# A change to a kernel

A Trainium2 kernel in Tile. Each change is traced through the code before it is run; then its result is given, and at the end why.

## The inputs

From the reference program:

~~~python
D_MODEL = 1024
BATCH = 1
SEQ = 1024
DEPTH = 2
DEC_BATCH = 1
DEC_SEQ = 64
PAST_LEN = 128
CHUNK = 64
N_A = DEPTH // 2
N_B = DEPTH - N_A
RMS_EPS = 1e-5
RW_HEAD = 64
RW_HEADS = D_MODEL // RW_HEAD
D_DECAY_LORA = 64
D_AAA_LORA = 64
D_GATE_LORA = 160
LNX_EPS = 64e-5
HEAD_DIM = 64
N_Q_HEADS = D_MODEL // HEAD_DIM
N_KV_HEADS = 4
GROUP = N_Q_HEADS // N_KV_HEADS
WINDOW = 128
WIN_CHUNKS = WINDOW // CHUNK
ROT_DIM = HEAD_DIM // 4
ROPE_THETA = 500000.0
ATTN_SCALE = 1.0 / math.sqrt(HEAD_DIM)
NEG_INF = -1e30
D_FF = ((8 * D_MODEL // 3 + 255) // 256) * 256
kernel_name = "yoco_rwkv7_swa_sink_stream_step"
_drawn_inputs = setup_inputs
def setup_inputs(seed: int = 0) -> dict:
    key = jax.random.key(seed)
    ks = iter(jax.random.split(key, 48))
    nrm = lambda shape, scale: jax.random.normal(next(ks), shape, jnp.float32) * scale
    gain = lambda shape: 1.0 + nrm(shape, 0.02)
    D = D_MODEL
    KVW = N_KV_HEADS * HEAD_DIM
    QW = N_Q_HEADS * HEAD_DIM
    return {
        "x_prompt": nrm((BATCH, SEQ, D), 1.0),
        "x_sample": nrm((DEC_BATCH, DEC_SEQ, D), 1.0),
        "state_wkv": nrm((N_A, DEC_BATCH, RW_HEADS, RW_HEAD, RW_HEAD), 0.5),
        "state_shift": nrm((N_A, DEC_BATCH, D), 1.0),
        "cache_k": nrm((DEC_BATCH, WINDOW, N_KV_HEADS, HEAD_DIM), 1.0),
        "cache_v": nrm((DEC_BATCH, WINDOW, N_KV_HEADS, HEAD_DIM), 1.0),
        "norm_mix": gain((DEPTH, D)),
        "norm_ffn": gain((DEPTH, D)),
        "rw_mu": jax.random.uniform(next(ks), (N_A, 6, D), jnp.float32),
        "rw_w_rkv": nrm((N_A, 3, D, D), D ** -0.5),
        "rw_w0": -1.5 + nrm((N_A, D), 1.0),
        "rw_w1": nrm((N_A, D, D_DECAY_LORA), D ** -0.5),
        "rw_w2": nrm((N_A, D_DECAY_LORA, D), 0.1 * D_DECAY_LORA ** -0.5),
        "rw_a0": nrm((N_A, D), 0.1),
        "rw_a1": nrm((N_A, D, D_AAA_LORA), D ** -0.5),
        "rw_a2": nrm((N_A, D_AAA_LORA, D), 0.5 * D_AAA_LORA ** -0.5),
        "rw_g1": nrm((N_A, D, D_GATE_LORA), D ** -0.5),
        "rw_g2": nrm((N_A, D_GATE_LORA, D), D_GATE_LORA ** -0.5),
        "rw_k_k": 0.85 + nrm((N_A, D), 0.02),
        "rw_k_a": gain((N_A, D)),
        "rw_r_k": nrm((N_A, RW_HEADS, RW_HEAD), 0.1),
        "rw_lnx_w": gain((N_A, D)),
        "rw_lnx_b": nrm((N_A, D), 0.02),
        "rw_w_o": nrm((N_A, D, D), D ** -0.5),
        "kv_norm": gain((D,)),
        "w_kv": nrm((D, 2 * KVW), D ** -0.5),
        "b_kv": nrm((2 * KVW,), 0.02),
        "w_q": nrm((N_B, D, QW), D ** -0.5),
        "b_q": nrm((N_B, QW), 0.02),
        "attn_sinks": nrm((N_B, N_KV_HEADS, GROUP), 1.0),
        "w_o": nrm((N_B, QW, D), QW ** -0.5),
        "b_o": nrm((N_B, D), 0.02),
        "ffn_w_in": nrm((DEPTH, D, 2 * D_FF), D ** -0.5),
        "ffn_w_out": nrm((DEPTH, D_FF, D), D_FF ** -0.5),
        "norm_final": gain((D,)),
    }
def setup_inputs(seed=0):
    import zlib
    import numpy as np
    out = dict(_drawn_inputs(seed))
    spreads = {}
    factors = {'norm_ffn': 2.966,
     'rw_w1': 6.173,
     'rw_w2': 5.738,
     'rw_k_k': 30.844,
     'rw_lnx_w': 4.653,
     'rw_lnx_b': 4.156,
     'kv_norm': 8.184,
     'b_kv': 8.128,
     'b_q': 8.0,
     'attn_sinks': 64.0,
     'b_o': 16.154,
     'norm_final': 23.221}
    for name, (base, spread) in spreads.items():
        noise = np.random.default_rng([zlib.crc32(name.encode()), seed]).standard_normal(out[name].shape)
        drawn = base * np.exp(spread * noise) if base else spread * noise
        out[name] = __import__('jax').numpy.asarray(drawn.astype(out[name].dtype))
    for name, factor in factors.items():
        out[name] = (out[name] * factor).astype(out[name].dtype)
    return out
~~~

## The kernel

This version passes the check below. Parts that the changes do not touch are left out, as marked.

~~~python
import math
from collections import deque, namedtuple
from contextlib import ExitStack
import concourse.bass as bass
import concourse.tile as tile
from concourse import mybir
from concourse._compat import with_exitstack
F32 = mybir.dt.float32
F32R = mybir.dt.float32r
AF = mybir.ActivationFunctionType
ALU = mybir.AluOpType
AX = mybir.AxisListType
PSUM = bass.MemoryType.PSUM
DRAM = bass.MemoryType.DRAM
EM05 = math.exp(-0.5)
LNX_EPS = 64e-5
def bc(ap, n):
    return ap.unsqueeze(len(ap.shape)).broadcast_to(list(ap.shape) + [n])
def mid(ap, n):
    return ap.unsqueeze(1).broadcast_to([ap.shape[0], n] + list(ap.shape[1:]))
class Two:
    def __init__(self, tc):
        self.tc, self.pe = tc, 0
    def at(self, pe, rest):
        self.pe, self.tc.cur_priority = int(pe * 1000000), int(rest * 1000000)
    def __enter__(self):
        self.rest, self.tc.cur_priority = self.tc.cur_priority, self.pe
    def __exit__(self, *a):
        self.pe, self.tc.cur_priority = self.tc.cur_priority, self.rest
        return False
class Rwkv:
    def __init__(self, tc, sb, ps, cst, scr):
        self.tc, self.nc, self.sb, self.ps, self.c, self.scr = tc, tc.nc, sb, ps, cst, scr
        self.n = 0
        self.two = Two(tc)
    def t(self, shape, tag, bufs=1, dt=F32):
        self.n += 1
        return self.sb.tile(shape, dt, name=f"r_{tag}_{self.n}", tag=tag, bufs=bufs)
    def p(self, shape, tag, bufs):
        self.n += 1
        return self.ps.tile(shape, F32, name=f"p_{tag}_{self.n}", tag=tag, bufs=bufs)
    def pp(self):
        return self.p([128, 512], "rp", 2)
    def pc(self):
        return self.p([128, 512], "rc", 2)
    def mm(self, *a, **k):
        with self.two:
            self.nc.tensor.matmul(*a, **k)
    def tr(self, *a):
        with self.two:
            self.nc.tensor.transpose(*a)
    def tmp(self, n=64):
        return self.t([128, 8, 65], "rt", 3)[:, :, :n]
    def start(self):
        nc = self.nc
        self.W = self.sb.tile([128, 8, 64], F32, name="W", tag="W", bufs=1)
        nc.gpsimd.memset(self.W, 0.0)
    def prep(self, ch):
        nc, c = self.nc, self.c
        V, S, G = nc.vector, nc.scalar, nc.gpsimd
        r = self.t([128, 8, 64], "r_r")
        k = self.t([128, 8, 64], "r_k")
        a = self.t([128, 8, 64], "r_a")
        s = self.t([128, 8, 64], "r_s", 2)
        flat = lambda x: x.rearrange("p a b -> p (a b)")
        for x, n in ((s, "s"), (k, "k"), (a, "a"), (r, "r")):
            nc.sync.dma_start(flat(x), self.scr[n][ch])
        kkr, sq = self.tmp(), self.tmp()
        G.tensor_tensor(out=kkr, in0=k, in1=bc(c["k_k"], 64), op=ALU.mult)
        S.activation(sq, kkr, AF.Square)
        pn = self.pp()[0:64, 0:16].rearrange("p (par j) -> p par j", par=2)
        for j in range(8):
            self.mm(pn[:, :, j], lhsT=sq[:, j, :], rhs=c["bd"][:, 0:128:64], start=True, stop=True)
        n4 = self.t([128, 32], "n4")
        for q in range(4):
# ... lines 76 to 78 left out
        V.reciprocal(out=n4, in_=n4)
        nl = self.t([128, 32], "nl", 3)
        V.transpose(out=nl, in_=n4)
        IP, P = s, self.tmp(65)
# ... lines 83 to 85 left out
        S.activation(IP, s, AF.Exp, scale=-1.0)
        PC = self.t([128, 8], "PC", 3)
        V.tensor_copy(PC, P[:, :, 63])
        AR = self.t([128, 8, 2, 64], "AR", 3)
        BK = self.t([128, 8, 2, 64], "BK")
        V.tensor_tensor(out=AR[:, :, 1, :], in0=r, in1=P, op=ALU.mult)
        kp = self.t([128, 8, 64], "rkr")
        V.scalar_tensor_tensor(out=kp, in0=a, scalar=-1.0, in1=bc(c["k_a"], 64), op0=ALU.add, op1=ALU.mult)
        V.scalar_tensor_tensor(out=kp, in0=kp, scalar=1.0, in1=k, op0=ALU.add, op1=ALU.mult)
        V.tensor_tensor(out=BK[:, :, 1, :], in0=kp, in1=IP, op=ALU.mult)
        V.tensor_tensor(out=a, in0=a, in1=kkr, op=ALU.mult)
        V.tensor_tensor(out=BK[:, :, 0, :], in0=a, in1=IP, op=ALU.mult)
        V.scalar_tensor_tensor(out=AR[:, :, 0, :], in0=kkr, scalar=-1.0, in1=Pex, op0=ALU.mult, op1=ALU.mult)
        G.tensor_tensor(out=kp, in0=kp, in1=r, op=ALU.mult)
        G.tensor_tensor(out=kp, in0=kp, in1=bc(c["r_k"], 64), op=ALU.mult)
        X = self.t([128, 16, 128], "G", 2)
        flat2 = lambda x: x.rearrange("p a b -> p (a b)")
        for g in range(2):
            ps = [self.pp().rearrange("p (a b) -> p a b", a=4) for _ in range(2)]
            for i in range(4):
                for par in range(2):
                    h = slice(64 * par, 64 * par + 64)
                    self.mm(ps[par][:, i, :], lhsT=flat2(BK[h, 4 * g + i]), rhs=flat2(AR[h, 4 * g + i]), start=True, stop=True)
            for par in range(2):
                V.tensor_tensor(out=X[:, 8 * par + 4 * g:8 * par + 4 * g + 4, :], in0=ps[par], in1=mid(c["mask"], 4), op=ALU.mult)
        vf = self.t([128, 8, 64], "vf", 3)
        nc.sync.dma_start(flat(vf), self.scr["v"][ch])
        pb = self.pp()
        self.mm(pb, lhsT=c["bd"], rhs=flat(kp), start=True, stop=True)
        V.tensor_tensor(out=flat(vf), in0=pb, in1=flat(vf), op=ALU.mult)
        return dict(AR=AR, BK=BK, X=X, PC=PC, vf=vf, nl=nl)
    def prep2(self, d):
        nc = self.nc
        V, S = nc.vector, nc.scalar
        AR, X = d["AR"], d["X"]
        d["W"] = self.inverse(X, d["nl"])
        Xh = X.rearrange("p (par j) t -> p j par t", par=2)
        V.tensor_copy(Xh[0:64, :, 0, 0:64], AR[0:64, :, 0, :])
        S.copy(Xh[0:64, :, 1, 0:64], AR[64:128, :, 0, :])
        flat2 = lambda x: x.rearrange("p a b -> p (a b)")
        BT = d["BT"] = self.t([128, 16, 64], "BT")
        ps = [self.pp().rearrange("p (a b) -> p a b", a=8) for _ in range(2)]
        for i in range(8):
            for par in range(2):
                h = slice(64 * par, 64 * par + 64)
                self.tr(ps[par][:, i, :], flat2(d["BK"][h, i]), self.c["id"][h, h])
        for par in range(2):
            S.copy(BT[:, 8 * par:8 * par + 8, :], ps[par])
    def inverse(self, X, nl):
        nc, c = self.nc, self.c
        V, S, G = nc.vector, nc.scalar, nc.gpsimd
        W = self.W
        Xh = X.rearrange("p (par j) t -> p j par t", par=2)
        st = self.t([128, 1024], "f4", 2)
        for q in range(4):
            d = 32 * (q % 2)
            src = Xh[d:d + 32, :, q // 2, d:d + 32].rearrange("p j t -> p t j").unsqueeze(2).broadcast_to([32, 32, 4, 8])
            S.copy(st[32 * q:32 * q + 32].rearrange("p (t g j) -> p t g j", g=4, j=8), src)
        N12 = self.t([128, 8, 32], "in12")
        S.copy(N12[0:32], Xh[0:32, :, 0, 32:64])
        S.copy(N12[64:96], Xh[0:32, :, 1, 32:64])
        NL = self.t([128, 1024], "f4", 2)
        V.transpose(out=NL, in_=st)
        NL = NL.rearrange("p (a b) -> p a b", a=32)
        V.tensor_tensor(out=NL, in0=NL, in1=mid(nl, 32), op=ALU.mult)
        one = NL.rearrange("p a b -> p (a b)")[:, 32:1024:66]
        ev = NL.rearrange("p (a two) b -> p a two b", two=2)
        Z = self.t([128, 1024], "f4", 2).rearrange("p (h c r b) -> p h c r b", h=2, c=4, r=4)
        tm = Z.rearrange("p h c r b -> p (h c r b)")[:, 0:512].rearrange("p (a b) -> p a b", b=32)
        V.tensor_tensor(out=tm, in0=bc(one, 32), in1=ev[:, :, 0, :], op=ALU.mult)
        V.tensor_tensor(out=ev[:, :, 1, :], in0=ev[:, :, 1, :], in1=tm, op=ALU.add)
# ... lines 157 to 170 left out
        XL = Z[:, :, 0]
        q4 = lambda x: x.rearrange("p h r (q f) -> p h (r q) f", f=4)[:, :, :, 0:2]
        V.tensor_copy(q4(XL), q4(Z[:, :, 3]))
        xe = XL.rearrange("p h r (a two) -> p h r a two", two=2)
        tm = Z[:, :, 1, :, 0:16]
        V.tensor_tensor(out=tm, in0=xe[:, :, :, :, 1], in1=one.unsqueeze(1).unsqueeze(1).broadcast_to([128, 2, 4, 16]), op=ALU.mult)
        V.tensor_tensor(out=xe[:, :, :, :, 0], in0=xe[:, :, :, :, 0], in1=tm, op=ALU.add)
        D3 = self.t([128, 3, 8, 32], "ixd")
        XD, WD, QT = D3[:, 0], D3[:, 1], D3[:, 2]
        for h in range(2):
            XO = Z[:, h, 1].rearrange("p a b -> p (a b)")
            V.transpose(out=XO, in_=XL[:, h].rearrange("p a b -> p (a b)"))
        for h in range(2):
            XO = Z[:, h, 1].rearrange("p a b -> p (a b)").rearrange("p (r g j) -> p j r g", r=4, g=4)
            V.tensor_copy(WD.rearrange("p j (r h g) -> p h j r g", r=4, h=2)[:, h], XO)
        V.transpose(out=XD.rearrange("p a b -> p (a b)"), in_=WD.rearrange("p a b -> p (a b)"))
# ... lines 187 to 190 left out
        ps = self.pc()[:, 0:256].rearrange("p (a b) -> p a b", a=8)
        for j in range(8):
            for lo in (0, 64):
                self.mm(ps[lo + 32:lo + 64, j, :], lhsT=N12[lo:lo + 32, j, :], rhs=XD[lo:lo + 32, j, :],
                                 start=True, stop=True)
        S.copy(QT[32:64], ps[32:64])
        V.tensor_copy(QT[96:128], ps[96:128])
        ps = self.pc()[:, 0:256].rearrange("p (a b) -> p a b", a=8)
        for j in range(8):
            for lo in (32, 96):
                self.mm(ps[lo - 32:lo, j, :], lhsT=QT[lo:lo + 32, j, :], rhs=WD[lo:lo + 32, j, :],
                                 start=True, stop=True)
        S.copy(W[0:32, :, 32:64], ps[0:32])
        V.tensor_copy(W[64:96, :, 32:64], ps[64:96])
        return W
    def chain(self, ch, d, M):
        nc = self.nc
        V, S, G = nc.vector, nc.scalar, nc.gpsimd
        sv = self.t([128, 16, 64], "sv")
        nc.sync.dma_start(sv[64:128].rearrange("p a b -> p (a b)"), self.scr["vt"][ch * 64:ch * 64 + 64, :])
        svh = sv.rearrange("p (j par) v -> p j par v", par=2)
        V.tensor_copy(svh[0:64, :, 0, :], M[0:64])
        S.copy(svh[0:64, :, 1, :], M[64:128])
        E = lambda x: x.rearrange("p (a b) -> p a b", a=8)
        Y, U0p = E(self.p([128, 512], "ry", 1)), E(self.pc())
        X, BT, W = d["X"], d["BT"], d["W"]
        heads = [(i, i // 2, slice(64 * (i % 2), 64 * (i % 2) + 64)) for i in range(16)]
        for i, j, h in heads:
            self.mm(U0p[h, j, :], lhsT=X[:, 8 * (i % 2) + j, 0:64], rhs=sv[:, i, :], start=True, stop=True)
        for i, j, h in heads:
            self.mm(Y[h, j, :], lhsT=d["AR"][h, j, 1, :], rhs=M[h, j, :], start=j == 0, stop=False)
        U0 = self.t([128, 8, 64], "yc")
        S.copy(U0, U0p)
        Up = E(self.pc())
        for i, j, h in heads:
            self.mm(Up[h, j, :], lhsT=W[h, j, :], rhs=U0[h, j, :], start=True, stop=True)
        V.tensor_copy(svh[0:64, :, 0, :], Up[0:64])
        S.copy(svh[0:64, :, 1, :], Up[64:128])
        Sp = E(self.pc())
        for i, j, h in heads:
            self.mm(Sp[h, j, :], lhsT=BT[:, 8 * (i % 2) + j, :], rhs=sv[:, i, :], start=True, stop=True)
        for i, j, h in heads:
            self.mm(Y[h, j, :], lhsT=X[:, 8 * (i % 2) + j, 64:128], rhs=sv[:, i, :], start=False, stop=j == 7)
        Mn = self.t([128, 8, 64], "M", 2)
        V.tensor_tensor(out=Mn, in0=Sp, in1=M, op=ALU.add)
        V.tensor_tensor(out=Mn, in0=Mn, in1=bc(d["PC"], 64), op=ALU.mult)
        return Mn, Y
    def post(self, ch, d, Y):
        nc, c = self.nc, self.c
        V, S, G = nc.vector, nc.scalar, nc.gpsimd
        flat = lambda x: x.rearrange("p a b -> p (a b)")
        vf, g = d["vf"], self.t([128, 8, 64], "g")
        nc.sync.dma_start(flat(g), self.scr["g"][ch])
        G.tensor_tensor(out=vf, in0=vf, in1=bc(c["lnx_b"], 64), op=ALU.add)
        G.tensor_tensor(out=vf, in0=vf, in1=g, op=ALU.mult)
        G.tensor_tensor(out=g, in0=g, in1=bc(c["lnx_w"], 64), op=ALU.mult)
        sm = self.t([128, 4, 8], "sm", 2)
        V.tensor_reduce(out=sm[:, 0, :], in_=Y, axis=AX.X, op=ALU.add)
        V.tensor_scalar(out=sm[:, 0, :], in0=sm[:, 0, :], scalar1=-1.0 / 64, scalar2=None, op0=ALU.mult)
        yc = self.t([128, 8, 64], "yc")
        V.tensor_tensor(out=yc, in0=Y, in1=bc(sm[:, 0, :], 64), op=ALU.add)
        S.activation(Y, yc, AF.Square)
        V.tensor_reduce(out=sm[:, 1, :], in_=Y, axis=AX.X, op=ALU.add)
        V.tensor_scalar(out=sm[:, 2, :], in0=sm[:, 1, :], scalar1=1.0 / 64, scalar2=LNX_EPS, op0=ALU.mult, op1=ALU.add)
        G.tensor_tensor(out=sm[:, 3, :], in0=sm[:, 2, :], in1=c["power"], op=ALU.pow)
        G.tensor_tensor(out=yc, in0=yc, in1=bc(sm[:, 3, :], 64), op=ALU.mult)
        for j in range(8):
            self.tr(Y[0:64, j, :], yc[0:64, j, :], c["id"][0:64, 0:64])
            self.mm(Y[64:128, j, :], lhsT=yc[64:128, j, :], rhs=c["id"][64:128, 64:128], start=True, stop=True)
        V.tensor_tensor(out=g, in0=Y, in1=g, op=ALU.mult)
        V.tensor_tensor(out=vf, in0=g, in1=vf, op=ALU.add)
        nc.sync.dma_start(self.scr["z"][ch], flat(vf))
LOW = (2.5, 4.5)
D, T_P, T_S, NCH = 1024, 1024, 64, 17
NF = 22
RMS_EPS = 1e-5
TA, TB, TBJ = 512, 576, 580
SOFF = 516
SCALE = 0.125
VEC = ("norm_mix0 norm_mix1 norm_ffn0 norm_ffn1 kv_norm norm_final mu0 mu1 mu2 mu3 mu4 mu5 "
       "a0 k_k k_a r_k lnx_w lnx_b b_q b_o shift b_kv sinks").split()
RING, EXTRA, EARLY = 11, 4, 13
Pair = namedtuple("Pair", "tag hi lo")
class Dense:
    def __init__(self, tc, sb, ps, c):
        self.tc, self.nc, self.sb, self.ps, self.c = tc, tc.nc, sb, ps, c
        self.n = self.turn = 0
        self.more = self.esb = None
        self.mixed = []
        self.spare, self.early = deque("x" * RING), deque()
    def t(self, shape, tag, bufs, dt=F32, sb=None):
        self.n += 1
        return (sb or self.sb).tile(shape, dt, name=f"{tag}_{self.n}", tag=tag, bufs=bufs)
    def st(self, w=584):
        return self.t([128, w], "st", 4)
    def tmp(self):
        return self.t([128, 580], "es", 4, sb=self.esb) if self.esb else self.st()
    def hx(self):
        return self.t([128, 584], "hx", 8)
    def bank(self):
        self.n += 1
        return self.ps.tile([128, 512], F32, name=f"dp_{self.n}", tag="dp", bufs=3)
    def raw(self):
        return self.t([128, 512], "wr", 3)
    def weight(self, src, rows=128, raw=None):
        return [self.piece(src[:, o:min(o + 512, src.shape[1])], rows, raw) for o in range(0, src.shape[1], 512)]
    def piece(self, src, rows=128, raw=None):
        nc = self.nc
        n = src.shape[1]
        hi, lo = self.t([128, 512], "wh", 6, F32R), self.t([128, 512], "wl", 6, F32R)
        self.turn += 1
        x, h, l = (raw or self.raw)()[:rows, :n], hi[:rows, :n], lo[:rows, :n]
        nc.sync.dma_start(x, src)
        nc.scalar.copy(h, x)
        (nc.gpsimd if self.turn % 3 == 0 else nc.vector).tensor_tensor(out=l, in0=x, in1=h, op=ALU.subtract)
        return h, l
    @staticmethod
    def part(w, o, n):
        h, l = w[o // 512]
        o %= 512
        return h[:, o:o + n], l[:, o:o + n]
    def pair(self, late=False):
        t = (self.early if self.early and not (late and self.spare) else self.spare).popleft()
        pool, bufs = {"x": (self.sb, RING), "m": (self.more, EXTRA), "e": (self.esb, EARLY)}[t]
        return Pair(t, *[self.t([128, 580], t + n, bufs, F32R, pool) for n in "hl"])
    def free(self, *pairs):
        for p in pairs:
            if p.tag != "e":
                self.spare.append(p.tag)
            elif self.esb:
                self.early.append(p.tag)
    def split(self, x, rows=128, eng=None, late=False):
        T = x.shape[1] if len(x.shape) == 2 else x.shape[1] * x.shape[2]
        p = self.pair(late)
        hi, lo = p.hi[:rows, :T], p.lo[:rows, :T]
        if len(x.shape) == 3:
            hi, lo = (y.rearrange("p (c t) -> p c t", t=64) for y in (hi, lo))
        self.nc.scalar.copy(hi, x)
        (eng or self.nc.vector).tensor_tensor(out=lo, in0=x, in1=hi, op=ALU.subtract)
        return p
    def mm(self, ps, parts):
        last = len(parts) - 1
        for i, (wh, wl, xh, xl) in enumerate(parts):
            self.nc.tensor.matmul(ps, lhsT=wh, rhs=xh, start=i == 0, stop=False)
            self.nc.tensor.matmul(ps, lhsT=wh, rhs=xl, start=False, stop=False)
            self.nc.tensor.matmul(ps, lhsT=wl, rhs=xh, start=False, stop=i == last)
    def full(self, src, xs, groups, evac):
        w = self.weight(src)
        for off, n in groups:
            ps = self.bank()[:, :n]
            self.mm(ps, [(*self.part(w, k * 128, 128), x.hi[:, off:off + n], x.lo[:, off:off + n]) for k, x in enumerate(xs)])
            evac(off, n, ps)
    def first(self, ws, xs, groups, evac):
        (off, n), = groups
        ps = [self.bank()[:, :n] for _ in ws]
        for k, x in enumerate(xs):
            for w, p in zip(ws, ps):
                (wh, wl), xh, xl = self.part(w, k * 128, 128), x.hi[:, off:off + n], x.lo[:, off:off + n]
                self.nc.tensor.matmul(p, lhsT=wh, rhs=xh, start=k == 0, stop=False)
                self.nc.tensor.matmul(p, lhsT=wl, rhs=xh, start=False, stop=False)
                self.nc.tensor.matmul(p, lhsT=wh, rhs=xl, start=False, stop=k == 7)
        for j, p in enumerate(ps):
            evac(j, off, n, p)
    def low(self, src, M, tag):
        nc, w = self.nc, self.t([128, 8, 2, M], tag, 1, F32R, self.esb)
        n = min(8, 512 // M)
        for k in range(0, 8, n):
            x, q = self.raw()[:, :n * M], slice(k, k + n)
            nc.sync.dma_start(x, src[:, k * M:k * M + n * M])
            x = x.rearrange("p (k m) -> p k m", m=M)
            nc.scalar.copy(w[:, q, 0, :], x)
            nc.vector.tensor_tensor(out=w[:, q, 1, :], in0=x, in1=w[:, q, 0, :], op=ALU.subtract)
        return w
    def low_banks(self, tag, groups):
        self.n += len(groups)
        return [self.ps.tile([128, 512], F32, name=f"lp_{self.n}_{i}", tag=tag, bufs=2) for i in range(len(groups))]
    def low_step(self, ps, w, k, x, groups):
        M = w.shape[3]
        wk = w[:, k].rearrange("p s m -> p (s m)")
        parts = [(0, 2 * M, x.hi), (0, M, x.lo)] if M <= 64 else [(0, M, x.hi), (M, 2 * M, x.hi), (0, M, x.lo)]
        if k == 7:
            parts.reverse()
        for (o, n), p in zip(groups, ps):
            for i, (a, b, y) in enumerate(parts):
                self.nc.tensor.matmul(p[:b - a, :n], lhsT=wk[:, a:b], rhs=y[:, o:o + n],
                                      start=k == 0 and i == 0, stop=k == 7 and i == len(parts) - 1)
    def low_sum(self, p, M, n):
        t = (self.t([128, 290], "ls", 2, sb=self.esb) if n <= 290 else self.tmp())[:M, :n]
        self.nc.scalar.copy(t, p[M:2 * M, :n])
        self.nc.vector.tensor_tensor(out=t, in0=p[:M, :n], in1=t, op=ALU.add)
        return t
    def behind(self, i, before):
        info = mybir.DependencyInfo(mybir.DependencyClass.Sync, mybir.DependencyReason.DATA)
        self.tc.add_manual_dep(i.ins, before.ins.name, info, reason="order")
    def stack(self, t, x, q):
        n = x.shape[0]
        self.nc.scalar.copy(t[:n, q], x)
        self.nc.vector.tensor_tensor(out=t[n:2 * n, q], in0=x, in1=t[:n, q], op=ALU.subtract)
class Norm:
    def __init__(self, dn, T, fast=False):
        self.dn, self.T, self.fast, self.k = dn, T, fast, 0
        self.blocks = [(b, o, min(128, T - o)) for b, o in enumerate(range(0, T, 128))]
    def add(self, x):
        dn, T, nc, k = self.dn, self.T, self.dn.nc, self.k
        self.k += 1
        if k == 0:
            self.acc = dn.t([128, 584], "lo", 2)
            nc.vector.tensor_tensor(out=self.acc[:, :T], in0=x, in1=x, op=ALU.mult)
            return
        sq = dn.tmp()
        nc.scalar.activation(sq[:, :T], x, AF.Square)
        e = nc.vector if self.fast or k in (2, 4, 6, 7) else nc.gpsimd
        e.tensor_tensor(out=self.acc[:, :T], in0=self.acc[:, :T], in1=sq[:, :T], op=ALU.add)
    def finish(self):
        dn, T, nc, c = self.dn, self.T, self.dn.nc, self.dn.c
        rn = dn.t([128, 8], "rn", 2)
        ps = dn.bank()
        for b, o, n in self.blocks:
            nc.tensor.matmul(ps[:n, b:b + 1], lhsT=self.acc[:, o:o + n], rhs=c["ones"][:, 0:1], start=True, stop=True)
        out = self.rs = dn.t([128, 584], "rstd", 1)
        full = T // 128
        for r, q in ((128, slice(0, full)), (T % 128, slice(full, full + 1))):
            if r and q.stop > q.start:
                nc.scalar.activation(rn[:r, q], ps[:r, q], AF.Sqrt, scale=1.0 / D, bias=c["eps_r"][:r])
                nc.vector.reciprocal(out=rn[:r, q], in_=rn[:r, q])
        dgs = dn.t([128, 584], "lo", 2)
        f, r = 128 * full, T % 128
        nc.vector.tensor_tensor(out=dgs[:, :f].rearrange("p (b q) -> p b q", q=128), in0=mid(c["id"], full), in1=bc(rn[:, 0:full], 128), op=ALU.mult)
        if r:
            nc.vector.tensor_scalar(out=dgs[:r, f:T], in0=c["id"][:r, :r], scalar1=rn[:r, full:full + 1], scalar2=None, op0=ALU.mult)
        yield
        for g, w, n in ((0, f, 128), (f, r, r)):
            if w:
                p = dn.bank()
                nc.tensor.matmul(p[:, :w], lhsT=c["ones"][:n, :], rhs=dgs[:n, g:g + w], start=True, stop=True)
                nc.scalar.copy(out[:, g:g + w], p[:, :w])
def go(job, *sides):
    for _ in job:
        for s in sides:
            next(s, None)
    for s in sides:
        for _ in s:
            pass
def several(n, gen):
    while True:
        for _ in range(n):
            if next(gen, gen) is gen:
                return
        yield
@with_exitstack
def tile_stream_step(ctx: ExitStack, tc: tile.TileContext, I, O):
    nc = tc.nc
    V, S, G = nc.vector, nc.scalar, nc.gpsimd
    cp = ctx.enter_context(tc.tile_pool(name="const", bufs=1))
    sb = ctx.enter_context(tc.tile_pool(name="dense", bufs=1))
    ps = ctx.enter_context(tc.tile_pool(name="psum", bufs=1, space=PSUM))
    dp = ctx.enter_context(tc.tile_pool(name="scratch", bufs=1, space=DRAM))
# ... lines 448 to 451 left out
    def load(half):
        hs = []
        for j in range(8):
            h = dn.hx()
            nc.sync.dma_start(h[:, 1:513], xin[half][:, j, :512])
            if half == "B":
                nc.sync.dma_start(h[:, SOFF + 1:SOFF + 65], xin[half][:, j, 512:576])
                G.memset(h[:, 513:SOFF + 1], 0.0)
            hs.append(h)
        return hs
    def const(n):
        c[n] = cp.tile(list(I[n].shape), F32, name="c_" + n, tag=n)
        nc.sync.dma_start(c[n], I[n])
    for n, w, x in (("eps_r", 1, RMS_EPS), ("power", 8, -0.5)):
        c[n] = cp.tile([128, w], F32, name=n, tag=n)
        G.memset(c[n], x)
    S.activation(cp.tile([128, 1], F32, name="warm", tag="warm"), c["eps_r"], AF.Sqrt)
    hA = load("A")
    const("id")
    vecs = cp.tile([128, 8 * len(VEC)], F32, name="vecs", tag="vecs")
    nc.sync.dma_start(vecs, I["vecs"])
    vec = {n: vecs[:, 8 * i:8 * i + 8] for i, n in enumerate(VEC)}
    c.update({n: vec[n] for n in ("k_k", "k_a", "r_k", "lnx_w", "lnx_b")})
    c["ones"] = cp.tile([128, 128], F32, name="ones", tag="ones")
    G.memset(c["ones"], 1.0)
    mu1 = cp.tile([128, 48], F32, name="mu1", tag="mu1")
    i0 = 8 * VEC.index("mu0")
    V.tensor_scalar(out=mu1, in0=vecs[:, i0:i0 + 48], scalar1=-1.0, scalar2=1.0, op0=ALU.mult, op1=ALU.add)
    scr = {n: dp.tile([NCH, 128, 512], F32, name="s_" + n, tag="s_" + n) for n in ("r", "k", "a", "g", "v", "z", "s")}
    scr["vt"] = dp.tile([NCH * 64, D], F32, name="s_vt", tag="s_vt")
    hlast = cp.tile([128, 8], F32, name="hlast", tag="hlast")
    shout = cp.tile([128, 2, 8], F32, name="shout", tag="shout")
    def put(name, half, j, stg):
        c0 = halves[half][2]
        dst = scr[name][c0:c0 + 8, :, j * 64:j * 64 + 64].rearrange("c p t -> p c t")
        nc.sync.dma_start(dst, stg[:, 0:512].rearrange("p (c t) -> p c t", t=64))
        if half == "B":
            nc.sync.dma_start(scr[name][16, :, j * 64:j * 64 + 64], stg[:, SOFF:SOFF + 64])
    def inputs(half, hs):
# ... lines 491 to 493 left out
        T = TA if half == "A" else TBJ
        norm = Norm(dn, T, fast=half == "A")
        pool = (3, 5, 7) if half == "A" else ()
        for j, h in enumerate(hs):
            norm.add(h[:, 1:T + 1])
            if half == "B":
# ... lines 500 to 505 left out
        yield
        for j, h in enumerate(hs):
            if j in pool:
                G.tensor_tensor(out=h[:, 1:T + 1], in0=h[:, 1:T + 1], in1=rs[:, :T], op=ALU.mult)
            else:
                i = V.scalar_tensor_tensor(out=h[:, 1:T + 1], in0=h[:, 1:T + 1], scalar=vec["norm_mix0"][:, j:j + 1], in1=rs[:, :T],
                                           op0=ALU.mult, op1=ALU.mult)
                if half == "A" and j:
                    dn.behind(i, dn.mixed[j - 1])
            if half == "A":
# ... lines 516 to 526 left out
    def mix(hs, m, T, xs, late):
        for j, h in enumerate(hs):
            x = dn.tmp()[:, :T]
            S.activation(x, h[:, 1:T + 1], AF.Identity, scale=mu1[:, 8 * m + j:8 * m + j + 1])
            dn.mixed.append(V.scalar_tensor_tensor(out=x, in0=h[:, 0:T], scalar=vec[f"mu{m}"][:, j:j + 1], in1=x, op0=ALU.mult, op1=ALU.add))
            xs.append(dn.split(x, eng=G if j % (2 if T == TA else 4) else V, late=late))
            yield
    copy_out = {"A": V.tensor_copy, "B": S.copy}
    mixed = {"A": (TA, [(0, 512)]), "B": (TBJ, [(0, 290), (290, 290)])}
    def streamed(hs, half, name, step):
        for k, _ in enumerate(mixes(half, hs, name)):
            yield
            step(k, xs[half + name][k])
            dn.free(xs[half + name][k])
    def decay(half, hs):
        T, groups = mixed[half]
        c0 = halves[half][2]
        ps = dn.low_banks("rp", groups)
        yield from streamed(hs, half, "w", lambda k, x: dn.low_step(ps, low["w1"], k, x, groups))
        y = dn.pair(late=half == "B")
        for (o, n), p in zip(groups, ps):
            x, q = dn.low_sum(p, 64, n), slice(o, o + n)
            S.activation(x, x, AF.Tanh)
            dn.stack(y.hi, x, q)
# ... lines 551 to 553 left out
        def summed(hh, ch, n, sg):
            acc, out = dn.bank(), dn.st()
            for j in range(4):
                nc.tensor.matmul(acc[:, j * n:j * n + n], lhsT=sg[:n, j * 128:j * 128 + 128], rhs=c["tri"][:n, :n], start=True, stop=True)
            copy_out[half](out[:, :4 * n].rearrange("p (c j t) -> p c j t", j=4, t=64), acc[:, :4 * n].rearrange("p (j c t) -> p c j t", j=4, t=64))
            nc.sync.dma_start(scr["s"][ch:ch + n // 64, :, hh * 256:hh * 256 + 256].rearrange("c p f -> p c f"),
                              out[:, :4 * n].rearrange("p (c f) -> p c f", f=256))
# ... lines 561 to 564 left out
        for hh in range(2):
# ... lines 566 to 572 left out
            V.tensor_tensor(out=wb[96:97], in0=x[64:65], in1=wb[64:65], op=ALU.subtract)
            for b, (o, ch, n) in enumerate(blocks):
                p, sg = dn.bank(), dn.st()
                nc.tensor.matmul(p[:n, :], lhsT=y.hi[:, o:o + n], rhs=wa, start=True, stop=False)
                nc.tensor.matmul(p[:n, :], lhsT=y.lo[:97, o:o + n], rhs=wb[:97], start=False, stop=True)
                S.activation(sg[:n, :512], p[:n, :], AF.Sigmoid)
                if old:
# ... lines 580 to 585 left out
    def rate(half, hs, two):
        T, groups = mixed[half]
        ps = dn.low_banks("rc", groups)
        yield from streamed(hs, half, "a", lambda k, x: dn.low_step(ps, low["a1"], k, x, groups))
        two.append(dn.pair(late=half == "B"))
        y = two[0].hi
        for (o, n), p in zip(groups, ps):
            dn.stack(y, dn.low_sum(p, 64, n), slice(o, o + n))
        yield
        for j in range(8):
            if j % 2 == 0:
# ... lines 597 to 600 left out
                V.tensor_tensor(out=wb[:64], in0=x, in1=wa[:64], op=ALU.subtract)
            stg, m = dn.st(), slice(j % 2 * 128, j % 2 * 128 + 128)
            for o, n in groups:
                p = dn.bank()[:, :n]
                nc.tensor.matmul(p, lhsT=wa[:, m], rhs=y[:, o:o + n], start=True, stop=False)
                nc.tensor.matmul(p, lhsT=wb[:64, m], rhs=y[:64, o:o + n], start=False, stop=True)
                S.activation(stg[:, o:o + n], p, AF.Sigmoid, bias=vec["a0"][:, j:j + 1])
# ... lines 608 to 612 left out
        def step(k, x):
            dn.low_step(pa, low["g1a"], k, x, groups)
            dn.low_step(pb, low["g1b"], k, x, groups)
# ... lines 616 to 653 left out
                nc.tensor.transpose(p[:, b * 128:b * 128 + 128], stg[:, b * 128:b * 128 + 128], c["id"])
# ... lines 655 to 660 left out
                nc.tensor.transpose(p[:64, :128], stg[:, SOFF:SOFF + 64], c["id"])
# ... lines 662 to 685 left out
    def all(gen):
        for _ in gen:
            pass
    def take(n, gen):
        for _ in range(n):
            next(gen, None)
            yield
    def both(*gens):
        while [g for g in gens if next(g, g) is not g]:
            yield
    def held(gen):
        for _ in range(8):
            while not dn.spare:
                yield
            next(gen)
            yield
    def wait(n):
        for _ in range(n):
            yield
    def chain(*gens):
        for g in gens:
            yield from g
    def mixed_in(half, get, xs, res):
        T, groups, c0 = halves[half]
        for j in range(8):
            x = get()[:, :T]
            nc.sync.dma_start(x.rearrange("p (c t) -> p c t", t=64),
                              scr["z"][c0:c0 + T // 64, :, j * 64:j * 64 + 64].rearrange("c p t -> p c t"))
            xs.append(dn.split(x))
            nc.sync.dma_start(x, xin[half][:, j, :])
            res.append(x)
            yield
    def mix_out(half, xs, norm):
        T, groups, c0 = halves[half]
        for j, x in enumerate(norm.x):
            dn.full(I["rwo"][j], xs, groups,
                    lambda o, n, p: V.tensor_tensor(out=x[:, o:o + n], in0=p, in1=x[:, o:o + n], op=ALU.add))
            norm.add(x)
            if j == 7:
                dn.free(*xs)
            yield
    def fresh(half, x, fast=False):
        n = Norm(dn, halves[half][0], fast)
        n.x, n.rs = x, None
        return n
    def normed(norm, gain, xs):
        T = norm.T
        if norm.rs is None:
            yield from norm.finish()
            yield
        for j in range(8):
            x = dn.st()[:, :T]
            V.scalar_tensor_tensor(out=x, in0=norm.x[j][:, :T], scalar=vec[gain][:, j:j + 1], in1=norm.rs[:, :T],
                                   op0=ALU.mult, op1=ALU.mult)
            xs.append(dn.split(x, eng=G if j % 2 else V))
            yield
    class Ffn:
        def __init__(self, half, l, x, xs, keep=1):
            self.l, self.x, self.xs, self.keep, self.acts = l, x, xs, keep, {}
            self.T, self.groups, _ = halves[half]
        def up(self, f):
            xs = self.xs
            a, t = dn.pair(), {}
# ... lines 749 to 782 left out
        def main(self):
            for f in range(NF):
                self.up(f)
                if f % 2 == 0 and 0 < f <= NF - 2 * self.keep:
                    all(self.down(f - 2))
                yield
        def rest(self, norm):
            def add(m, _):
                norm.add(self.x[m][:, :self.T])
            for f in range(NF - 2 * self.keep, NF, 2):
                yield from self.down(f, after=add if f == NF - 2 else None)
    def final(half, norm, x, o=0):
        yield from norm.finish()
        rs = norm.rs
        yield
        n = norm.T
        for j in range(8):
            y = x[j][:, o:o + n]
            V.scalar_tensor_tensor(out=y, in0=y, scalar=vec["norm_final"][:, j:j + 1], in1=rs[:, :n], op0=ALU.mult, op1=ALU.mult)
            nc.sync.dma_start(O["y" + half][:, j, o:o + n], y)
            yield
    def prio(p):
        tc.cur_priority = int(p * 1000000)
    prio(0)
    ectx = ExitStack()
    dn.esb = ectx.enter_context(tc.tile_pool(name="early", bufs=1, side="right"))
# ... lines 809 to 811 left out
    first = inputs("A", hA)
# ... lines 813 to 818 left out
    two = {"A": [], "B": []}
# ... lines 820 to 833 left out
    rsb = rctx.enter_context(tc.tile_pool(name="rwkv", bufs=1, side="right"))
# ... lines 835 to 837 left out
    M = rw.t([128, 8, 64], "M", 2)
    G.memset(M, 0.0)
    def recur(chunks, M, base, low):
# ... lines 841 to 843 left out
        for i, ch in enumerate(chunks):
# ... lines 845 to 849 left out
            M, Y = rw.chain(ch, d, M)
# ... lines 851 to 857 left out
    M = recur(range(8), M, 1, LOW[0])
# ... lines 859 to 867 left out
    M = recur(range(8, 16), M, 3, LOW[1])
    nc.sync.dma_start(O["wkv_p"], M.rearrange("p a b -> p (a b)"))
    M = rw.t([128, 8, 64], "M", 2)
    nc.sync.dma_start(M.rearrange("p a b -> p (a b)"), I["s0"])
    M = recur([16], M, 3.5, LOW[1] + 0.4)
# ... lines 873 to 879 left out
    F = Ffn("A", 0, xA, x0)
    all(F.main())
    rctx.close()
    asb = ctx.enter_context(tc.tile_pool(name="attn", bufs=1, side="right"))
    A = Attention(tc, asb, ps, c, dn, vec, I, O)
    dn.more = asb
# ... lines 886 to 903 left out
    F = Ffn("B", 0, xB, x0)
# ... lines 905 to 921 left out
    F = Ffn("A", 1, xA, x0, keep=2)
# ... lines 923 to 931 left out
    F = Ffn("B", 1, xB, x0)
# ... lines 933 to 939 left out
class Attention:
    def __init__(self, tc, sb, ps, c, dn, vec, I, O):
        self.tc, self.nc, self.sb, self.ps, self.c, self.dn, self.vec, self.I, self.O = tc, tc.nc, sb, ps, c, dn, vec, I, O
        nc = self.nc
        t = lambda shape, n: sb.tile(shape, F32, name=n, tag=n, bufs=1)
        self.kT, self.kS = t([128, 2, T_P], "kT"), t([128, 2, 192], "kS")
        self.v, self.vC, self.vS = t([128, 8, 256], "vtok"), t([128, 256], "vC"), t([64, 256], "vS")
        self.swapped = t([128, 576], "swapped")
        nc.gpsimd.memset(self.swapped, 0.0)
        nc.sync.dma_start(self.kS[:, :, 0:128], I["ck"])
        nc.sync.dma_start(self.vC, I["cv"])
        self.n = 0
    def t(self, shape, tag, bufs):
        self.n += 1
        return self.sb.tile(shape, F32, name=f"a_{tag}_{self.n}", tag=tag, bufs=bufs)
    def rope(self, x, dst, T, groups, cs):
        nc, t = self.nc, self.swapped
        for a in (0, 64):
            nc.sync.dma_start(t[a:a + 8, :T], x[a + 8:a + 16, :T])
            nc.sync.dma_start(t[a + 8:a + 16, :T], x[a:a + 8, :T])
        nc.vector.tensor_tensor(out=t[:, :T], in0=t[:, :T], in1=cs[:, 1, :T], op=ALU.mult)
        for o, n, to in dst:
            a, b, y = cs[:, 0, o:o + n], t[:, o:o + n], x[:, o:o + n]
            if len(to.shape) == 3:
                a, b, y = (z.rearrange("p (c t) -> p c t", t=64) for z in (a, b, y))
            nc.gpsimd.tensor_tensor(out=to, in0=y, in1=a, op=ALU.mult)
            nc.vector.tensor_tensor(out=to, in0=to, in1=b, op=ALU.add)
    def angles(self, half, T):
        cs = self.t([128, 2, 576], "cs", 1)
        self.nc.sync.dma_start(cs[:, :, :T], self.I["cs" + half])
        return cs
    def keys(self, half, xs, hv, cs):
        nc, dn, I, O = self.nc, self.dn, self.I, self.O
# ... lines 973 to 983 left out
                nc.tensor.transpose(p[:, b * 128:b * 128 + 128], stg[:, b * 128:b * 128 + 128], self.c["id"])
# ... lines 985 to 987 left out
                nc.tensor.transpose(p[:64, :128], stg[:, 512:576], self.c["id"])
# ... lines 989 to 1010 left out
    def queries(self, half, xs, hv, cs):
        T, groups, _ = hv
        q = self.q = self.t([128, 9, 8, 64], "q", 1)
        yield from self.late(self.I["wq"], 8, xs, groups, "b_q",
                             lambda j, stg: self.rope(stg, [(0, T, q[:, :T // 64, j, :])], T, groups, cs))
    def attend(self, half):
        for i in range(8 if half == "A" else 9):
            self.chunk(half, i, self.q)
    def chunk(self, half, i, q):
        nc, dn, c = self.nc, self.dn, self.c
        V, S, G = nc.vector, nc.scalar, nc.gpsimd
# ... lines 1022 to 1031 left out
        for m in range(2):
            sc = []
            mx = self.t([128, 6, 4], "mx", 2)
            for par in range(2):
                self.n += 1
                p = self.ps.tile([128, 512], F32, name=f"sc_{self.n}", tag="rc", bufs=2)[:, :2 * nk].rearrange("p (a k) -> p a k", a=2)
# ... lines 1038 to 1049 left out
            P = []
# ... lines 1051 to 1061 left out
            po = self.ps.tile([128, 512], F32, name=f"po_{self.n}", tag="ry", bufs=1)[:, :256]
            eTs = []
            for par in range(2):
# ... lines 1065 to 1069 left out
                pt = self.ps.tile([128, 512], F32, name=f"pt_{self.n}", tag="rp", bufs=2).rearrange("p (s g q) -> p s g q", s=2, g=2)
# ... lines 1071 to 1073 left out
                        nc.tensor.transpose(pt[0:n, si, g, :], e[:, g, at:at + n], c["id"])
# ... lines 1075 to 1083 left out
    def outputs(self, hv, xs):
        T, q = hv[0], self.q
        for j in range(8):
            xs.append(self.dn.split(q[:, :T // 64, j, :]))
            yield
    def out(self, xs, x, hv, norm):
        nc, dn, I = self.nc, self.dn, self.I
        T, groups, _ = hv
        for j in range(8):
            dn.full(I["wo"][j], xs, groups,
                    lambda o_, n, p: nc.vector.scalar_tensor_tensor(
                        out=x[j][:, o_:o_ + n], in0=p, scalar=self.vec["b_o"][:, j:j + 1], in1=x[j][:, o_:o_ + n],
                        op0=ALU.add, op1=ALU.add))
            norm.add(x[j][:, :T])
            if j == 7:
                dn.free(*xs)
            yield
# ... lines 1101 to 1105 left out
    tiles = lambda w: w.reshape(8, 128, -1, 128).transpose(2, 1, 0, 3).reshape(-1, 128, 1024)
# ... lines 1107 to 1141 left out
def _constants():
# ... lines 1143 to 1147 left out
    mask = np.tile(np.concatenate([exc, inc], 1), (2, 1))
# ... lines 1149 to 1153 left out
    def cs(pos):
        ang = pos.astype(f32)[:, None] * inv[None, :]
        out = np.zeros((128, 2, len(pos)), f32)
        out[:, 0] = 1
        for b in (0, 8, 64, 72):
            out[b:b + 8, 0], out[b:b + 8, 1] = np.cos(ang).T, np.sin(ang).T * (1 if b % 64 else -1)
        return out
# ... lines 1161 to 1163 left out
_OUT = {"yA": (128, 8, 512), "yB": (128, 8, 576), "wkv_p": (128, 512), "wkv_s": (128, 512), "shift_p": (128, 8), "shift_s": (128, 8),
        "k_p": (128, 2, 128), "k_s": (128, 2, 128), "v_p": (128, 256), "v_s": (128, 256)}
def _unlay(o):
    import numpy as np
    tok = lambda x: x.transpose(2, 1, 0).reshape(-1, D)
    yA, yB = tok(o["yA"]), tok(o["yB"])
    wkv = lambda x: x.reshape(2, 64, 8, 64).transpose(2, 0, 3, 1).reshape(1, 1, 16, 64, 64)
    key = lambda x: x.transpose(2, 1, 0).reshape(1, 128, 4, 64)
    val = lambda x: x.reshape(1, 128, 4, 64)
    sh = lambda x: x.T.reshape(1, 1, D)
    r = (np.concatenate([yA, yB[:512]], 0)[None], yB[512:][None], wkv(o["wkv_p"]), sh(o["shift_p"]), key(o["k_p"]), val(o["v_p"]),
         wkv(o["wkv_s"]), sh(o["shift_s"]), key(o["k_s"]), val(o["v_s"]))
    return tuple(np.ascontiguousarray(x) for x in r)
def kernel(**inputs):
    import concourse.bacc as _bacc
    import concourse.tile as _tile
    from concourse.bass_utils import run_bass_kernel_spmd as _run
    nc = _bacc.Bacc("TRN2", target_bir_lowering=False, num_devices=1)
    arrays = _lay(inputs)
    I = {n: nc.dram_tensor("in_" + n, x.shape, mybir.dt.from_np(x.dtype), kind="ExternalInput").ap() for n, x in arrays.items()}
    O = {n: nc.dram_tensor("out_" + n, s, F32, kind="ExternalOutput").ap() for n, s in _OUT.items()}
    with _tile.TileContext(nc, schedule_with_timeline_sim=True) as tc:
        tile_stream_step(tc, I, O)
    r = _run(nc, [{"in_" + n: x for n, x in arrays.items()}], core_ids=[0])
    return _unlay({n: r.results[0]["out_" + n] for n in _OUT})
~~~

## The check

Each version is built for the chip and then run in the instruction-level simulator with its race detector on. The run must end, and the outputs must be finite and agree with the reference within bounds. A version can fail by a data race, a semaphore race, a deadlock, NaN or inf, wrong values, a read of memory that it has not written, or a refusal by the build. The simulator fills memory that was never written with NaN and refuses most reads of bytes that still belong to an earlier tile. Tile gives a tile its slot at its first write; tiles of one tag take their slots in the order in which the code first writes them, while other ready work may be reordered; a deadlock over slots is found when the kernel is built.

## Change 1, to the kernel above

~~~diff
--- before.py
+++ after.py
@@ -124,13 +124,11 @@
         S.copy(Xh[0:64, :, 1, 0:64], AR[64:128, :, 0, :])
         flat2 = lambda x: x.rearrange("p a b -> p (a b)")
         BT = d["BT"] = self.t([128, 16, 64], "BT")
-        ps = [self.pp().rearrange("p (a b) -> p a b", a=8) for _ in range(2)]
-        for i in range(8):
-            for par in range(2):
-                h = slice(64 * par, 64 * par + 64)
-                self.tr(ps[par][:, i, :], flat2(d["BK"][h, i]), self.c["id"][h, h])
-        for par in range(2):
-            S.copy(BT[:, 8 * par:8 * par + 8, :], ps[par])
+        for g in range(2):
+            ps = self.pp()
+            for i in range(4):
+                self.tr(ps[:, 128 * i:128 * i + 128], flat2(d["BK"][:, 4 * g + i]), self.c["id"])
+            S.copy(flat2(BT[:, 8 * g:8 * g + 8, :]), ps)
     def inverse(self, X, nl):
         nc, c = self.nc, self.c
         V, S, G = nc.vector, nc.scalar, nc.gpsimd
@@ -217,8 +215,11 @@
         heads = [(i, i // 2, slice(64 * (i % 2), 64 * (i % 2) + 64)) for i in range(16)]
         for i, j, h in heads:
             self.mm(U0p[h, j, :], lhsT=X[:, 8 * (i % 2) + j, 0:64], rhs=sv[:, i, :], start=True, stop=True)
-        for i, j, h in heads:
-            self.mm(Y[h, j, :], lhsT=d["AR"][h, j, 1, :], rhs=M[h, j, :], start=j == 0, stop=False)
+        out = lambda j, par: Y[64 * (j % 2):64 * (j % 2) + 64, j // 2 * 2 + par, :]
+        for q in range(0, 8, 2):
+            for n, (j, par) in enumerate(((q, 0), (q + 1, 1), (q + 1, 0), (q, 1))):
+                h = slice(64 * par, 64 * par + 64)
+                self.mm(out(j, par), lhsT=d["AR"][h, j, 1, :], rhs=M[h, j, :], start=q == 0 and n < 2, stop=False)
         U0 = self.t([128, 8, 64], "yc")
         S.copy(U0, U0p)
         Up = E(self.pc())
@@ -228,9 +229,10 @@
         S.copy(svh[0:64, :, 1, :], Up[64:128])
         Sp = E(self.pc())
         for i, j, h in heads:
-            self.mm(Sp[h, j, :], lhsT=BT[:, 8 * (i % 2) + j, :], rhs=sv[:, i, :], start=True, stop=True)
-        for i, j, h in heads:
-            self.mm(Y[h, j, :], lhsT=X[:, 8 * (i % 2) + j, 64:128], rhs=sv[:, i, :], start=False, stop=j == 7)
+            self.mm(Sp[h, j, :], lhsT=BT[:, i, :], rhs=sv[:, i, :], start=True, stop=True)
+        for q in range(0, 8, 2):
+            for j, par in ((q, 0), (q + 1, 0), (q, 1), (q + 1, 1)):
+                self.mm(out(j, par), lhsT=X[:, 8 * par + j, 64:128], rhs=sv[:, 2 * j + par, :], start=False, stop=q == 6 and par == 1)
         Mn = self.t([128, 8, 64], "M", 2)
         V.tensor_tensor(out=Mn, in0=Sp, in1=M, op=ALU.add)
         V.tensor_tensor(out=Mn, in0=Mn, in1=bc(d["PC"], 64), op=ALU.mult)
@@ -254,9 +256,8 @@
         V.tensor_scalar(out=sm[:, 2, :], in0=sm[:, 1, :], scalar1=1.0 / 64, scalar2=LNX_EPS, op0=ALU.mult, op1=ALU.add)
         G.tensor_tensor(out=sm[:, 3, :], in0=sm[:, 2, :], in1=c["power"], op=ALU.pow)
         G.tensor_tensor(out=yc, in0=yc, in1=bc(sm[:, 3, :], 64), op=ALU.mult)
-        for j in range(8):
-            self.tr(Y[0:64, j, :], yc[0:64, j, :], c["id"][0:64, 0:64])
-            self.mm(Y[64:128, j, :], lhsT=yc[64:128, j, :], rhs=c["id"][64:128, 64:128], start=True, stop=True)
+        for q in range(0, 8, 2):
+            self.tr(flat(Y[:, q:q + 2, :]), flat(yc[:, q:q + 2, :]), c["id"])
         V.tensor_tensor(out=g, in0=Y, in1=g, op=ALU.mult)
         V.tensor_tensor(out=vf, in0=g, in1=vf, op=ALU.add)
         nc.sync.dma_start(self.scr["z"][ch], flat(vf))
~~~

### Trace

1. The hunks, in order.
- `prep2`: sixteen half-width transposes become eight 128×128 transposes into two `rp` tiles. The block order of `BT` changes, and there are two `S.copy`.
- `chain`, first `Y` loop: new map `out(j, par)` into the `ry` bank, new issue order, new `start` flags.
- `chain`, `Sp` loop: reads `BT[:, i, :]`. Second `Y` loop: writes `out(j, par)` with new `stop` flags.
- `post`: eight transposes and eight identity matmuls become four 128×128 transposes from `yc` into `Y`.
- No tag, `bufs` count, tile shape or manual semaphore changes.

2. `BT` layout. `BK` is [128, 8, 2, 64], so `flat2(d["BK"][:, 4*g+i])` is [128, 128] with free index (s, t). Its transpose has partition (s, t) and column p = 64·par + channel.
- g=0, i=0: j=0, `ps` columns 0:128.
- g=0, i=3: j=3, columns 384:512.
- g=1, i=3: j=7, columns 384:512 of the second tile.

The copy puts `ps` column 128i + 64par + c into `BT` block 8g + 2i + par = 2j + par. In `heads`, i = 2j + par with `h` chosen by i % 2, so `lhsT=BT[:, i, :]` is head (j, par). For i=0 that is (0,0), for i=7 (3,1), for i=15 (7,1). Writer and reader agree. Each tile is 512 fp32, one 2 KiB bank, and all 512 columns are written before the copy. `BT` gets blocks 0:8 and 8:16, so all 16. The printed code has no other reader of `BT`.

3. `rp` slots. Each `pp()` tile is written by four transposes and released after its own `S.copy`. With `bufs=2`, and now one tile needed at a time, no slot cycle forms. `flat2(BT[:, 8g:8g+8, :])` is a contiguous 512-element run, and ScalarE may read PSUM.

4. The map `out`. Partition half = j % 2, slot = j//2·2 + par.
- (0,0): half 0, slot 0.
- (1,1): half 1, slot 1.
- (1,0): half 1, slot 0.
- (0,1): half 0, slot 1.
- (7,1): half 1, slot 7.

Sixteen heads cover the sixteen (half, slot) cells once each. The partitions inside a cell are still tokens and the columns are still value channels.

5. Written bits, first `Y` loop. The Trainium skill, "PSUM — Partial Sum Buffer", says a starting matmul clears the bits of the whole bank on the quadrants it writes, and that a matmul without start overwrites where the bit is clear. It also states that matmuls complete in program order.
- q=0, n=0, start: clears quadrants 0-1, writes slot 0.
- n=1, start: clears quadrants 2-3, writes slot 1.
- n=2: half 1, slot 0, bit clear, overwrites.
- n=3: half 0, slot 1, bit clear, overwrites.
- q=2, 4, 6: no start, fresh columns, overwrite.

Does the second start wipe the first group's bits? Its quadrants are 2-3 and slot 0 of half 0 lies in quadrants 0-1, so those bits survive. The interleaved `Up` and `Sp` starts are in `rc` banks.

6. Row tiles in the first `Y` loop. `lhsT=d["AR"][h, j, 1, :]` and `rhs=M[h, j, :]` start at partition 64·par, with K=64. The row tile is therefore par, and the column tile is j % 2.

Before the change, `Y[h, j, :]` used the same `h`. Row tile 0 wrote only quadrants 0-1, and row tile 64 only quadrants 2-3.

After the change:
- q=0, n=0: row 0, quadrants 0-1.
- n=1: row 64, quadrants 2-3.
- n=2: row 0, quadrants 2-3.
- n=3: row 64, quadrants 0-1.
- q=2, n=0: row 0, quadrants 0-1.

n=1 and n=2 are adjacent on TensorE, come from different row tiles of the same 64×64 tiling, and write the same bank on quadrants 2-3. So do n=3 and the next q's n=0 on quadrants 0-1. The same pattern recurs at q=4 and q=6.

7. Is there an order that closes this? The same PSUM page says different row tiles cannot access one bank at once and that software must synchronise them. It reports that two such writes into one bank × quadrant raise the collision error at four or more fp32 columns, and these write 64. The Trainium skill, "TensorE: Matmul & The Clock Gate", says matmuls in distinct row groups run concurrently, starting about 4 ns apart, so in-order completion does not keep the writes apart.

Tile gives two TensorE instructions queue order only. n=1 writes columns 64:128 and n=2 writes columns 0:64, disjoint bytes of one tile. No `add_manual_dep` or wait stands between them. Both read operands (`AR`, `M`) that are already complete, so neither stalls. The scheduler may place other TensorE work between them, but that is not synchronisation. The conflict is unguarded at the first `chain` call, ch=0.

8. Comparison with the removed `prep2` code. It alternated row tiles but sent them to `ps[par]`, two banks. The printed `inverse` loops send lo=0 to partitions 32:64 and lo=64 to 96:128, different quadrants. Each printed use in the passing version separates row tiles by bank or quadrant, and the new loop is the one that does not.

9. Second `Y` loop. `X[:, 8*par+j, 64:128]` and `sv[:, 2*j+par, :]` match the old pairing (i = 2j + par), use K=128, and so have a single row tile. Every cell has its bit set from step 5 and accumulates. `stop` falls on (6,1) and (7,1), the last matmul of each half.

10. `post`. The reductions are per partition and slot over 64 channels, so the mean, variance and `yc` follow the new layout unchanged. For q=0, `flat(yc[:, 0:2, :])` has partition (jj, t) with j = q + jj, and free index (par, v). Its transpose has partition (par, v) and column (jj, t), landing in `Y[:, q+jj, t]`. That is partition 64·par + v, slot j, column t, the layout the old code produced and the one `g` and `vf` use. For q=6 it fills columns 384:512. The output is fp32 within one bank. Tile orders these writes behind the `tensor_reduce` reads of `Y`, also through `yc`.

11. `recur` is partly left out, so anything it does with `Y` between `chain` and `post` is not traced.

12. Weighing. Layouts, flags, slots and shapes all close, so wrong values, NaN and deadlock have no support in the printed lines. The one open fault is step 7: row tiles 0 and 64 write one `ry` bank × quadrant back to back with only queue order, in every chunk. The forecast is a PSUM bank conflict reported as a data race. The remaining doubt is whether the check flags this pair or the schedule separates it.

Verdict before the run: it fails with a data race (chance of passing: 33 in 100).

### Result

The version failed with a data race.

~~~text
PsumBankConflict: PSUM bank conflict (core 0): PE WRITE(p_ry_55_2823) and the earlier PE WRITE(p_ry_55_2823) both use PSUM bank 7, partitions 64-95, and nothing orders them: the earlier instruction is PE instruction #1045 and engine PE is only synchronized with PE instructions through #1028. PSUM collision: two Tensor Engine matmuls from different row tiles (stationary operands at SBUF partitions 64 and 0, tiling mode 64x64) write the same PSUM bank quadrant (partitions 64-127 and 64-127) without ordering. The PE array runs different row tiles of one tiling mode concurrently; on trn2 this is NRT error 1004 (PSUM_COLLISION) at 4 or more fp32 columns per matmul and silently wrong sums at 1-2 columns.
Prior Instruction I-2842 :  PE Matmult out=[dt.float32@p_ry_55_2823_set+32832:[[512, 64], [1, 64]]] in=[dt.float32@r_M_1_2525_set+32832:[[512, 64], [1, 64]], dt.float32@r_AR_13_2562_set+65728:[[1024, 64], [1, 64]]] start_tensor_calc=True stop_tensor_calc=False tile_size=(64, 64) tile_position=(64, 64) 
Current Instruction I-2843 :  PE Matmult out=[dt.float32@p_ry_55_2823_set+32768:[[512, 64], [1, 64]]] in=[dt.float32@r_M_1_2525_set+64:[[512, 64], [1, 64]], dt.float32@r_AR_13_2562_set+192:[[1024, 64], [1, 64]]] start_tensor_calc=False stop_tensor_calc=False tile_size=(64, 64) tile_position=(0, 64) 
~~~

## Trying a fix

Steps 6 and 7 found it. I-2842 is n=1, head (1,1), stationary partition 64; I-2843 is n=2, head (1,0), partition 0. Both hit bank 7, partitions 64-127, from `p_ry_55_2823`. Zero-padding the `AR` stationaries to K=128 gives every first-loop write one row tile.

~~~diff
--- before.py
+++ after.py
@@ -123,4 +123,7 @@
         V.tensor_copy(Xh[0:64, :, 0, 0:64], AR[0:64, :, 0, :])
         S.copy(Xh[0:64, :, 1, 0:64], AR[64:128, :, 0, :])
+        V.tensor_copy(AR[0:64, :, 0, :], AR[0:64, :, 1, :])
+        V.memset(AR[64:128, :, 0, :], 0.0)
+        V.memset(AR[0:64, :, 1, :], 0.0)
         flat2 = lambda x: x.rearrange("p a b -> p (a b)")
         BT = d["BT"] = self.t([128, 16, 64], "BT")
@@ -219,6 +222,5 @@
         for q in range(0, 8, 2):
             for n, (j, par) in enumerate(((q, 0), (q + 1, 1), (q + 1, 0), (q, 1))):
-                h = slice(64 * par, 64 * par + 64)
-                self.mm(out(j, par), lhsT=d["AR"][h, j, 1, :], rhs=M[h, j, :], start=q == 0 and n < 2, stop=False)
+                self.mm(out(j, par), lhsT=d["AR"][:, j, par, :], rhs=M[:, j, :], start=q == 0 and n < 2, stop=False)
         U0 = self.t([128, 8, 64], "yc")
         S.copy(U0, U0p)
~~~

After both `Xh` copies, `AR` plane 0 is spare, so plane par can hold its head's 64 live rows and 64 zero rows. The product with `M` is unchanged, `start` flags and the `out` map stay, and no tile is added. Tile orders the in-place writes behind earlier `AR` reads. Risks are a left-out reader of `AR` and a second bank conflict hidden behind this one; both look small. Chance of passing: 86 in 100.

The patched version passed the check.

The run confirms that padding `AR` to K=128 removes the conflict and that no second fault shows; the patched version was not run on a chip. It cures the fault, because the first `Y` loop has one row tile left. The whole change stays. It gives up some freedom: the loop now also waits for three more VectorE writes into `AR` in `prep2`. Block-diagonal padding of `M` would also do, but needs a new tile.

## Why change 1 failed

The rule that decides is in the message and in the Trainium skill, "PSUM — Partial Sum Buffer": software must synchronise different row tiles of one tiling mode that write one bank × quadrant. Before the change, `Y[h, j, :]` took the same `h` as its operands, so each row tile kept to its own quadrants. With 64 fp32 columns per matmul a chip would raise the collision error, so it is harmed too (not run).

The trace in hindsight. Steps 6 and 7 decided it: the row tiles and the disjoint columns that they give for q=0 are those of the two instructions reported. Step 8 rests partly on `inverse`, which has left-out lines, and step 11 left `recur` untraced. The failing run settles the doubt in step 12: the check flags the pair because nothing orders the two matmuls. The patched version keeps the `BT` layout, the `out` map, the `start` flags and the `post` transposes, which supports steps 2, 4, 5, 9 and 10 in the simulator only. The trace named no second fault, and none showed.

To carry over. When a change remaps the PSUM outputs of matmuls that use only some of the array's rows (K=64 here), list for each matmul its row tile (operand start partition) and its bank × quadrant. Where two row tiles of one tiling mode share a bank × quadrant, look for a wait or an explicit drain between them, since TensorE queue order and disjoint columns do not separate them. Otherwise give each row tile its own bank or quadrants, or zero-pad the stationary operand to K=128 against finite moving rows, so that one row tile is left.
